# A change to a kernel

A Trainium2 kernel in raw Bass. Each change is traced through the code before it is run; then its result is given, and at the end why.

## The inputs

From the reference program:

~~~python
D_MODEL = 1024
BATCH = 1
SEQ = 512
DEPTH = 2
N_MIXERS = 2
HEAD_DIM = 64
ROPE_THETA = 10000.0
NORM_EPS = 1e-6
Q_BLOCK = 128
NSA_Q_HEADS = D_MODEL // HEAD_DIM
NSA_KV_HEADS = 4
NSA_GROUP = NSA_Q_HEADS // NSA_KV_HEADS
CMP_BLOCK = 32
CMP_STRIDE = 16
CMP_HIDDEN = 4 * HEAD_DIM
SEL_BLOCK = 64
SEL_TOPK = 8
SEL_Q_CHUNK = 32
NSA_WINDOW = 512
NSA_IN = NSA_Q_HEADS * HEAD_DIM + 6 * NSA_KV_HEADS * HEAD_DIM + 3 * NSA_Q_HEADS
SWA_Q_HEADS = D_MODEL // HEAD_DIM
SWA_KV_HEADS = 2
SWA_GROUP = SWA_Q_HEADS // SWA_KV_HEADS
SWA_WINDOW = 128
SWA_IN = SWA_Q_HEADS * HEAD_DIM + 2 * SWA_KV_HEADS * HEAD_DIM
MLP_HIDDEN = 4 * D_MODEL
DEPTH_2 = 1
GRID_W = 64
MEM_LEN = 256
HG_HEADS = 8
HG_DIM = 128
HG_WIDTH = HG_HEADS * HG_DIM
HG_CHUNK = 64
NA_HEADS = 8
NA_DIM = 64
NA_WIDTH = NA_HEADS * NA_DIM
NA_KH = 8
NA_KW = 16
CA_HEADS = 4
CA_DIM = 128
CA_WIDTH = CA_HEADS * CA_DIM
N_BRANCH = 3
D_FF = 2816
CONV_W = 3
EPS = 1e-6
F_FLOOR = 1e-12
MASK_NEG = -1e30
def setup_inputs(seed=0):
    out = dict(first_inputs(seed))
    for name, value in second_inputs(seed + 1).items():
        if name != "x":
            out[name + "_2"] = value
    return out
def setup_inputs(seed=0):
    import zlib
    import numpy as np
    out = dict(_drawn_inputs(seed))
    spreads = {}
    factors = {'nsa_phi_b1': 8.0,
     'nsa_phi_b2': 4.521,
     'swa_sinks': 5.165,
     'norm_mix_2': 8.0,
     'hg_gnorm_2': 8.0,
     'na_rpb_2': 30.488,
     'mem_norm_2': 8.0,
     'norm_ffn_2': 7.258,
     'conv_b_2': 39.517,
     'norm_final_2': 7.889}
    for name, (base, spread) in spreads.items():
        noise = np.random.default_rng([zlib.crc32(name.encode()), seed]).standard_normal(out[name].shape)
        drawn = base * np.exp(spread * noise) if base else spread * noise
        out[name] = __import__('jax').numpy.asarray(drawn.astype(out[name].dtype))
    for name, factor in factors.items():
        out[name] = (out[name] * factor).astype(out[name].dtype)
    return out
~~~

## The kernel

This version passes the check below. Parts that the changes do not touch are left out, as marked.

~~~python
import itertools
from contextlib import ExitStack
import numpy as np
import concourse.bass as bass
# ... lines 5 to 10 stand in the diff
AX = mybir.AxisListType
P = 128
S = 512
D = 1024
NT = S // P
DC = D // P
HD = 64
FFC = 2816 // P
GC = FFC // 2
NCMP = (S - 32) // 16 + 1
EPS = 1e-6
NEG = -1e30
# ... lines 23 to 26 left out
def constant_tables():
    p = np.arange(P)
    parts = {}
    parts["ident"] = np.eye(P)
    parts["ones"] = np.ones((P, P))
    rot = np.zeros((P, P))
    for m in range(P):
        if m % HD < HD // 2:
            rot[m + HD // 2, m] = -1.0
        else:
            rot[m - HD // 2, m] = 1.0
    parts["rot"] = rot
# ... lines 39 to 46 stand in the diff
    for b in range(NT):
        parts[f"cmp{b}"] = np.where(np.arange(NCMP)[None] * 16 + 31 <= b * P + p[:, None], 0.0, NEG)
    parts["cmp_any"] = np.stack([(b * P + p >= 31) * 1.0 for b in range(NT)], 1)
    c = np.arange(64)
    start = np.clip(c - 8, 0, 48)
    col = np.where((c[None] >= start[:, None]) & (c[None] < start[:, None] + 16), 0.0, NEG)
    parts["na_cols"] = np.concatenate([col, col], 0)
    parts["eps"] = np.full((P, 1), EPS)
    parts["half_pi"] = np.full((P, 1), np.pi / 2)
    off, at = {}, 0
# ... lines 57 to 62 stand in the diff
        masks[:, n] = same & ((p[:, None] // h) % 2 != (p[None] // h) % 2)
    return np.concatenate([a.astype(np.float32) for a in parts.values()], 1), off, masks
# ... lines 65 to 71 left out
def build(nc, T, out):
    _, off, _ = constant_tables()
    ctx = ExitStack()
    def sb(name, shape, dt=F32, stack=None):
        return (stack or ctx).enter_context(nc.sbuf_tensor(name, shape, dt))
    sems = {}
    def sem(name):
        if name not in sems:
            sems[name] = ctx.enter_context(nc.semaphore(name))
        return sems[name]
    with ExitStack() as over:
        GATE = sb("GATE", [P, DC, S], F32, over)
    X = sb("X", [P, DC, S])
    x_spill = nc.dram_tensor("x_spill", (P, DC, S), F32, kind="Internal").ap()
# ... lines 86 to 97 stand in the diff
    zeros = sb("zeros", [P, 1])
    cosT = sb("cosT", [P, S])
    sinT = sb("sinT", [P, S])
    tmp = [sb(f"tmp{i}", [P, S]) for i in range(2)]
    with ExitStack() as over:
# ... lines 103 to 108 stand in the diff
    stat = [sb(f"stat_{n}", [P, 8]) for n in ("neg", "four", "sum", "inv")]
# ... lines 110 to 118 left out
    with ExitStack() as over:
        sc = [sb(f"sc{i}", [P, S], F32, over) for i in range(2)]
        pr = [sb(f"pr{i}", [P, S], F32, over) for i in range(4)]
        QS = [sb(f"QS{i}", [P, S], F32R, over) for i in range(2)]
        with ExitStack() as one:
            KS = sb("KS", [P, 2, S], F32, one)
            KW = sb("KW", [P, 2, S], F32, one)
            VS = sb("VS", [P, NT, 2 * P], F32, one)
# ... lines 127 to 134 left out
            BIAS = sb("BIAS", [P, NJ, 64], F32, one)
# ... lines 136 to 142 stand in the diff
        with ExitStack() as one:
# ... lines 144 to 147 left out
        VV = [sb(f"VV{i}", [P, NT, P], F32R, over) for i in range(2)]
# ... lines 149 to 174 left out
    PA = [bank("PA0"), bank("PA1")]
    with ExitStack() as over:
        ACCS = over.enter_context(nc.psum_tensor("ACCS", [P, 2 * S], F32))
    PS = [bank("PS0"), bank("PS1")]
    with ExitStack() as over:
        HTP = over.enter_context(nc.psum_tensor("HTP", [P, 2, S], F32))
    PT = [bank("PT0"), bank("PT1")]
# ... lines 182 to 188 stand in the diff
    panel_ready = sem("panel_ready")
    panel_free = sem("panel_free")
    phase = sem("phase")
    dchain = sem("dchain")
    achain = sem("achain")
    def sl(n, lo=0, hi=None):
        a, w = off[n]
        return cst[:, a + lo:a + (w if hi is None else hi)]
    ident, ones, rot = sl("ident"), sl("ones"), sl("rot")
    def view(name):
        return T[name].rearrange("(k p) n -> p k n", p=P)
    def panel(w, k0, kc, n0):
        h = (kc + 1) // 2
        return [(lambda r, a=a, b=b: r[:, a:b, :], w[:, k0 + a:k0 + b, bass.ds(n0, P)])
                for a, b in ((0, h), (h, kc))]
    w_nsa, w_nsao, w_swa, w_swao = view("nsa_w_in"), view("nsa_w_out"), view("swa_w_in"), view("swa_w_out")
    w_up = [T["mlp_w_up"][l].rearrange("(k p) n -> p k n", p=P) for l in range(2)]
# ... lines 206 to 208 left out
    w_up2, w_dn2 = view("w_up_2"), view("w_down_2")
    def pair(w, n0, gap):
# ... lines 211 to 223 stand in the diff
    run(2, DC, lambda i: panel(w_nsa, 0, DC, D + 512 + i * P))
    run(2, DC, lambda i: panel(w_nsa, 0, DC, D + 1024 + i * P))
# ... lines 226 to 228 left out
        run(4, DC, lambda i, gp=gp: pair(w_nsa, gp * 512 + i * HD, 256))
    run(1, DC, lambda i: [(lambda r: r[:, 0:4, 0:48], w_nsa[:, 0:4, D + 1536:D + 1584]),
                          (lambda r: r[:, 4:8, 0:48], w_nsa[:, 4:8, D + 1536:D + 1584])])
    OUT0 = {"nsa": count_panels()}
# ... lines 233 to 235 left out
    MLP0 = [count_panels()]
# ... lines 237 to 252 left out
    GATES0 = {}
    def branch_runs(x, n):
        GATES0[x] = count_panels()
# ... lines 256 to 264 left out
    run(4, DC, lambda i: panel(w_in2, 0, DC, 5 * D + 1536 + i * P))
# ... lines 266 to 276 stand in the diff
            for entry in RUNS:
# ... lines 278 to 281 left out
                if isinstance(entry[0], str):
                    if attend:
                        attend(entry[0], [(p + j, (p + j) % 2, k) for j, (k, _) in enumerate(entry[1])])
                    else:
                        for j, (k, loads) in enumerate(entry[1]):
                            emit(e, p + j, (p + j) % 2, k, loads)
# ... lines 288 to 307 stand in the diff
        [(T["ada_b"].rearrange("l (j p) -> (l j) p", p=P), 0)],
# ... lines 309 to 325 left out
    NORM_MIX, MEM_NORM, NORM_FFN, NORM_FINAL, GNORM, COND = 64, 72, 80, 88, 96, 97
# ... lines 327 to 339 left out
        hi, other = QS[h % 2][lo:lo + HD, :], QS[h % 2][HD - lo:P - lo, :]
# ... lines 341 to 343 left out
        hi = dst[0][near, :]
# ... lines 345 to 482 left out
        grp, bank = plan.groups[G], plan.turn_banks[j % len(plan.turn_banks)]
# ... lines 484 to 499 left out
    block = ctx.enter_context(nc.Block())
# ... lines 501 to 512 stand in the diff
    @block.gpsimd
# ... lines 514 to 530 stand in the diff
        c = Counts()
# ... lines 532 to 555 left out
    def _(pe):
# ... lines 557 to 561 left out
        def transposes(srcs, n=P, m=P, bank=None, need=None):
# ... lines 563 to 565 left out
            for b, a in enumerate(srcs):
# ... lines 567 to 588 stand in the diff
            for t in range(part * size, part * size + size):
                if t == 0:
                    if p >= 2:
                        pe.wait_ge(panel_free, p - 1)
# ... lines 593 to 604 left out
        def panel_half(p, half):
# ... lines 606 to 618 left out
            if half == 1:
                mm.then_inc(panel_ready, 1)
                c["panel"] += 1
        def first_pair(x, n):
            p, ready = c["panel"], c["normed"] - DC
            a, b = p % 2, 1 - p % 2
# ... lines 625 to 647 stand in the diff
            b = len(kcs)
            if c["fresh"]:
# ... lines 650 to 662 stand in the diff
            u, r = c["turned"], c["copied"]
# ... lines 664 to 666 left out
            pe.matmul(PT[u % 2][:, :], rot, tmp[r % 2][:, :], start=True, stop=True).then_inc(sem("turned"), 1)
            c["turned"] += 1
            c["copied"] += 1
        def turn(bank=None):
# ... lines 671 to 674 left out
        def project(posts, x, N=S, first=None, between=None):
# ... lines 676 to 689 left out
        def col_sums(n, N=S, bank=PS[0]):
# ... lines 691 to 697 left out
        def row_sums(N=S, bank=PS[0]):
# ... lines 699 to 720 left out
        def spread(N=S, bank=PS[1]):
# ... lines 722 to 730 stand in the diff
        def attention(which):
# ... lines 732 to 802 left out
            else:
# ... lines 804 to 810 stand in the diff
# ... lines 811 to 819 left out
        def column_pairs(n):
            def pair(k):
# ... lines 822 to 825 left out
                if k == DC - 1:
# ... lines 827 to 832 stand in the diff
# ... lines 833 to 889 left out
# ... lines 890 to 896 stand in the diff
        summed_rows()
        norm_phase()
        project([rotate, turn] + [rotate] * 8, H)
# ... lines 900 to 906 stand in the diff
# ... lines 907 to 976 left out
# ... lines 977 to 982 stand in the diff
        c["normed"] += DC
        c["fresh"] = 1
        def turn_out(k):
# ... lines 986 to 992 stand in the diff
# ... lines 993 to 998 left out
    def _(act):
# ... lines 1000 to 1004 left out
        def link(ins):
            c["chain"] += 1
            ins.then_inc(achain, 1)
            act.wait_ge(achain, c["chain"])
        def aux(dst, src, name):
            act.dma_start(dst, src).then_inc(sem(name), 16)
        def squares(src, n, N=S, taken=None):
            for k in range(n):
                r = c["squares"]
                if r >= 2:
                    act.wait_ge(sem("square_used"), r - 1)
                if taken is not None:
                    act.wait_ge(sem("turned_taken"), taken + k + 1)
                if c["x_ready"]:
                    act.wait_ge(sem("x_ready"), c["x_ready"] + k + 1 - DC)
# ... lines 1020 to 1028 stand in the diff
                act.wait_ge(panel_free, p0 + k + 1)
                act.activation(tmp[4 + r % 2][:], src(k), ACT.Square).then_inc(sem("squared"), 1)
# ... lines 1031 to 1033 left out
            act.wait_ge(sem("square_used"), c["squares"])
# ... lines 1035 to 1038 left out
        def inverse_root(sums=PS[0], dst=PS[1], N=S, done="rms"):
            link(act.activation(tmp[3][:, 0:N], sums[:, 0:N], ACT.Ln, bias=sl("eps"), scale=1.0 / D))
            act.activation(dst[:, 0:N], tmp[3][:, 0:N], ACT.Exp, scale=-0.5).then_inc(sem(done), 1)
        def root(N=S, bank=PS[0]):
            act.activation(roots[:, 0:N // P], bank[:, 0:N // P], ACT.Sqrt, bias=sl("eps"), scale=1.0 / D).then_inc(sem("rooted"), 1)
        def scale_hi(dst, n, scale, shift, N=S):
# ... lines 1045 to 1054 left out
        zero_col = zeros[:, 0:1]
        def attention(which, before=None):
# ... lines 1057 to 1115 left out
        def mod_load(m):
            if m >= DC + 2:
                act.wait_ge(sem("mod_acc"), m - 1)
            act.dma_start(AD1[:, m % 2], ada_piece(m)).then_inc(sem(f"mod_loaded{m % 2}"), 16)
# ... lines 1120 to 1125 left out
        def mlp(l):
            if l == 0:
                mod_load(3 * DC)
# ... lines 1129 to 1145 stand in the diff
            act.wait_ge(sem("h_lo"), c["normed"])
        def norm(scale, shift):
            c["x_ready"] += DC
# ... lines 1149 to 1159 stand in the diff
            for src, row in c_tiles[r]:
# ... lines 1161 to 1174 left out
        squares(xs, DC, taken=DC + 4)
# ... lines 1176 to 1218 left out
        phase_end()
# ... lines 1220 to 1226 stand in the diff
        phase_end()
# ... lines 1228 to 1230 left out
        act.wait_ge(sem("rpb_eight"), 16)
# ... lines 1232 to 1238 stand in the diff
        norm(col1(NORM_MIX), None)
        def gate_sigmoid(h, j):
            p = HG0 + 5 * h
            act.wait_ge(panel_ready, p + j + 1)
            if j == 1 and h:
                act.wait_ge(panel_free, p)
# ... lines 1245 to 1331 left out
        for k in range(DC):
            act.wait_ge(sem("merged"), k + 1)
            act.activation(H[0][:, k, :], PA[(GATES0["ca"] + DC + k) % 2][:], ACT.Copy).then_inc(sem("merged_hi"), 1)
            if k + 2 < DC:
# ... lines 1336 to 1346 stand in the diff
        panel_squares(xs, OUT0["ffn"], weigh)
# ... lines 1348 to 1356 left out
    def _(dve):
# ... lines 1358 to 1362 left out
        def link(ins):
            c["chain"] += 1
            ins.then_inc(dchain, 1)
            dve.wait_ge(dchain, c["chain"])
        def taken(use, bank=None):
# ... lines 1368 to 1371 left out
        def split_out(dst, k, src, N=S, last=None):
            link(dve.tensor_copy(dst[0][:, k, 0:N], src))
            return dve.tensor_tensor(dst[1][:, k, 0:N], src, dst[0][:, k, 0:N].bitcast(F32), ALU.subtract)
        def panel_here():
# ... lines 1376 to 1381 stand in the diff
            if r >= 2:
                dve.wait_ge(sem("turned"), c["turned"])
            dve.tensor_scalar(tmp[r % 2][:, 0:N], pa[:, 0:N], scale, None, ALU.mult).then_inc(sem("copied"), 1)
# ... lines 1385 to 1393 left out
        def take_blocks(dst, nb=NT, bank=None):
            taken(lambda bank: dve.tensor_copy(dst, bank[:, 0:nb * P].rearrange("p (b n) -> p b n", b=nb)[:, :, 0:dst.shape[-1]]), bank)
        def project(items, N=S, between=None):
# ... lines 1397 to 1412 left out
        def rstd(N=S):
# ... lines 1414 to 1419 left out
        def norm(src, dst, n=DC, N=S, inverse=PS[1]):
            for i in range(n + 1):
                if i < n:
                    r = c["normed"]
                    if r >= 2:
                        dve.wait_ge(sem("h_full"), r - 1)
                    dve.tensor_tensor(tmp[r % 2][:, 0:N], src(i), inverse[:, 0:N], ALU.mult).then_inc(sem("normed"), 1)
                    c["normed"] += 1
# ... lines 1428 to 1434 stand in the diff
            c["rms"] += 1
# ... lines 1436 to 1440 left out
                dve.scalar_tensor_tensor(X[:, k, :], tmp[4 + k % 2][:], coef(k), X[:, k, :], ALU.mult, ALU.add).then_inc(sem("x_ready"), 1)
            c["squares"] += DC
        def add_square():
# ... lines 1444 to 1450 left out
            else:
# ... lines 1452 to 1459 stand in the diff
                else:
                    dve.tensor_tensor(dst[:, k, :], pa[:], dst[:, k, :], ALU.add).then_inc(panel_free, 1)
                if k < DC - 1:
                    add_square()
                if after and k:
                    after(k - 1)
            c["squares"] += 1
            if after:
                after(DC - 1)
        def attention(which, before=None):
# ... lines 1470 to 1545 left out
        def out_split(n):
            for k in range(n):
                c["of"] += 1
                dve.wait_ge(sem("of_hi"), c["of"])
# ... lines 1550 to 1566 stand in the diff
                w = ADA_FIRST[k]
# ... lines 1568 to 1578 left out
        def mod_apply(n):
# ... lines 1580 to 1582 left out
            for t, m in enumerate((1, 2, 4, 5)):
                if m // 2 == g:
                    link(dve.scalar_tensor_tensor(coefA[:, l, t, :], modT[:, l, m * 8:m * 8 + 8], 1.0,
# ... lines 1586 to 1591 stand in the diff
                else:
                    dve.tensor_tensor(Y[:, k, :], pa[:], Y[:, k, :], ALU.add).then_inc(panel_free, 1)
                if k == 0 and g:
                    mod_apply(2 + g)
# ... lines 1596 to 1615 stand in the diff
                    collect_squared(False, Y)
# ... lines 1617 to 1628 left out
        link(dve.tensor_scalar(tmp[1][:], tmp[0][:], sl("inv"), None, ALU.mult))
# ... lines 1630 to 1658 left out
        xs = lambda k: X[:, k, :]
        coef = lambda l, t: (lambda k: coefA[:, l, t, k:k + 1])
        dve.wait_ge(sem("inverse"), 2)
        norm(xs, H, inverse=tmp[2])
# ... lines 1663 to 1697 left out
        phase_end()
# ... lines 1699 to 1708 stand in the diff
        norm(xs, H)
        project([("rope", KS[:, 0, :], 1.0), ("turn", VS[:, :, 0:P], 1.0)] + [("rope", Y[:, k, :], HD ** -0.5) for k in range(8)])
        phase_end()
# ... lines 1712 to 1721 stand in the diff
        norm(xs, H)
        pview = lambda bank: bank[:].rearrange("p (b n) -> p b n", b=NT)
        def take_level(h, lv, r):
# ... lines 1725 to 1728 left out
            if lv == 0:
                ins = dve.tensor_tensor(diag, pview(PS[r % 2]), ident.rearrange("p (a n) -> p a n", a=1).broadcast_to([P, NT, P]), ALU.mult)
# ... lines 1731 to 1782 left out
                    def total(i, t=HTP):
                        return t[:].rearrange("p a (g s n) -> p a g s n", g=g, s=2)[:, :, :, i, 0:1]
# ... lines 1785 to 1833 left out
        for k in range(DC):
            pa = gated(k)
# ... lines 1836 to 1842 left out
        for k in range(DC):
            pa = gated(k)
# ... lines 1845 to 1866 stand in the diff
# ... lines 1867 to 1884 left out
    consts, _, masks = constant_tables()
# ... lines 1886 to 1907 left out
~~~

## The check

Each version is built for the chip and then run in the instruction-level simulator with its race detector on. The run must end, and the outputs must be finite and agree with the reference within bounds. A version can fail by a data race, a semaphore race, a deadlock, NaN or inf, wrong values, a read of memory that it has not written, or a refusal by the build. The simulator fills memory that was never written with NaN and refuses most reads of bytes that still belong to an earlier tile.

## Change 1, to the kernel above

~~~diff
--- before.py
+++ after.py
@@ -5,6 +5,8 @@
 from concourse import mybir
 F32 = mybir.dt.float32
 F32R = mybir.dt.float32r
+F16 = mybir.dt.float16
+BF16 = mybir.dt.bfloat16
 I32 = mybir.dt.int32
 ACT = mybir.ActivationFunctionType
 ALU = mybir.AluOpType
@@ -39,8 +41,7 @@
     inv = (1.0 / (10000.0 ** (np.arange(0, HD, 2) / HD)).astype(np.float32)).astype(np.float32)
     parts["inv"] = inv[p % (HD // 2)][:, None]
     key = np.arange(S)
-    for b in range(NT):
-        parts[f"causal{b}"] = np.where(key[None, :(b + 1) * P] <= b * P + p[:, None], 0.0, NEG)
+    parts["causal"] = np.where(key[None] <= (NT - 1) * P + p[:, None], 0.0, NEG)
     j = np.arange(P)
     parts["band"] = np.concatenate([np.where(j[None] > p[:, None], 0.0, NEG),
                                     np.where(j[None] <= p[:, None], 0.0, NEG)], 1)
@@ -57,6 +58,8 @@
     for n, a in parts.items():
         off[n] = (at, a.shape[1])
         at += a.shape[1]
+    for b in range(NT):
+        off[f"causal{b}"] = (off["causal"][0] + (NT - 1 - b) * P, (b + 1) * P)
     masks = np.zeros((P, 7, P), np.int32)
     for n, h in enumerate(LEVELS[:7]):
         same = p[:, None] // (2 * h) == p[None] // (2 * h)
@@ -86,12 +89,16 @@
     with ExitStack() as over:
         ADAH = sb("ADAH", [P, 4, ADA_N], F32, over)
     with ExitStack() as over:
+        H16 = [sb(f"H16_{i}", [P, DC, S], F16, over) for i in range(2)]
+        WH_mlp = sb("WH_mlp", [P, 2, 2, DC, P], F16, over)
+        RAWX_mlp = sb("RAWX_mlp", [P, 2, DC, P], F32, over)
+    with ExitStack() as over:
         KEPT = [sb(f"KEPT{i}", [P, DC, S], F32, over) for i in range(2)]
     H = [sb(f"H{i}", [P, DC, S], F32R) for i in range(2)]
     Y = sb("Y", [P, DC, S])
     RAW = sb("RAW", [P, 2, GC, P])
     W = [sb(f"W{i}", [P, 2, GC, P], F32R) for i in range(2)]
-    cst = sb("cst", [P, sum(w for _, w in off.values())])
+    cst = sb("cst", [P, constant_tables()[0].shape[1]])
     cols = sb("cols", [P, 4, P])
     modT = sb("modT", [P, 2, 48])
     coefA = sb("coefA", [P, 2, 4, DC])
@@ -103,6 +110,14 @@
         TURN0 = sb("TURN0", [P, 4, S], F32R, over)
     tmp += [sb(f"tmp{i}", [P, S]) for i in range(2, 6)]
     small = sb("small", [P, 16])
+    ones16 = sb("ones16", [P, P], BF16)
+    wsq = sb("wsq", [P, 8])
+    wroot, hroot = sb("w_root", [P, 8], I32), sb("h_root", [P, 1], I32)
+    wscale, winv = (sb(f"w_{n}", [P, 8]) for n in ("scale", "inv"))
+    hbound = sb("hbound", [P, 18])
+    hscale = sb("hscale", [P, 3])
+    hcoef = sb("hcoef", [P, 2, DC])
+    taps = sb("taps", [P, 2, 3])
     sinks = sb("sinks", [P, 2, 16])
     roots = sb("roots", [P, 8])
     peak4, sum4 = (sb(f"{n}4", [P, 2, NT]) for n in ("peak", "sum"))
@@ -136,7 +151,15 @@
     with ExitStack() as over:
         sb("A_lower", [P, DC, S], F32, over)
         HK = sb("hg_K", [P, 2, S], F32, over)
+    with ExitStack() as over:
+        sb("A_whole", [P, 2 * GC * S - DC * P // 2], F32, over)
+        JUNK_mlp = sb("JUNK_mlp", [P, DC, P], BF16, over)
     A = [sb(f"A{i}", [P, GC, S], F32R) for i in range(2)]
+    with ExitStack() as over:
+        WH_ffn = sb("WH_ffn", [P, 2, 2, DC, P], F16, over)
+        JUNK_ffn = sb("JUNK_ffn", [P, DC, P], BF16, over)
+        sb("OT_upper", [P, NT * D - DC * P // 2], F32, over)
+        RAWX_ffn = sb("RAWX_ffn", [P, 2, DC, P], F32, over)
     KM = sb("KM", [P, 4, 256])
     VM = sb("VM", [P, 2, S])
     with ExitStack() as over:
@@ -182,7 +205,7 @@
     with ExitStack() as over:
         ACCO = over.enter_context(nc.psum_tensor("ACCO", [P, 2 * S], F32))
     PO = [bank("PO0"), bank("PO1")]
-    w_loaded = [sem("w_loaded0"), sem("w_loaded1")]
+    w_loaded = [sem(f"w_loaded{i}") for i in range(4)]
     w_hi = sem("w_hi")
     w_hi_used = sem("w_hi_used")
     w_split = sem("w_split")
@@ -211,13 +234,16 @@
         return [(lambda r: r[:, 0:DC, 0:HD], w[:, :, bass.ds(n0, HD)]),
                 (lambda r: r[:, 0:DC, HD:P], w[:, :, bass.ds(n0 + gap, HD)])]
     RUNS = []
-    def run(n, kc, *specs):
+    HALVED = set()
+    def run(n, kc, *specs, half=False):
+        if half:
+            HALVED.update(range(count_panels(), count_panels() + n * len(specs)))
         RUNS.append((n, kc, specs))
     def count_panels():
         return sum(len(e[1]) if isinstance(e[0], str) else e[0] * len(e[2]) for e in RUNS if not isinstance(e, str))
     def mlp_runs(l):
         for g in range(4):
-            run(8, DC, lambda i, g=g: panel(w_up[l], 0, DC, g * D + i * P))
+            run(8, DC, lambda i, g=g: panel(w_up[l], 0, DC, g * D + i * P), half=True)
             run(8, DC, lambda i, g=g: panel(w_dn[l], g * DC, DC, i * P))
     run(8, DC, lambda i: panel(w_kv2, 0, DC, i * P))
     run(4, DC, lambda i: panel(w_nsa, 0, DC, D + i * P))
@@ -266,11 +292,31 @@
     branch_runs("ca", 2)
     OUT0["mix"] = count_panels()
     run(8, DC, lambda i: panel(w_out2, 0, DC, i * P))
+    FFN0 = count_panels()
     for g in range(2):
         run(GC, DC, lambda i, g=g: panel(w_up2, 0, DC, (g * GC + i) * P),
-            lambda i, g=g: panel(w_up2, 0, DC, (FFC + g * GC + i) * P))
+            lambda i, g=g: panel(w_up2, 0, DC, (FFC + g * GC + i) * P), half=True)
         OUT0["ffn"] = count_panels()
         run(8, GC, lambda i, g=g: panel(w_dn2, g * GC, GC, i * P))
+    PANELS = count_panels()
+    HALF = [p in HALVED for p in range(PANELS)]
+    ORDER = [sum(HALF[:p]) for p in range(PANELS)]
+    SLOT = [p % 4 if HALF[p] else p % 2 for p in range(PANELS)]
+    USES = [sum(SLOT[q] == SLOT[p] for q in range(p + 1)) for p in range(PANELS)]
+    PRIOR = [max((q for q in range(p) if SLOT[q] == SLOT[p]), default=None) for p in range(PANELS)]
+    REGION_FREE = {MLP0[0]: OUT0["nsa"] + 1, MLP0[1]: OUT0["swa"] + 1, FFN0: GATES0["ca"] + DC + 1}
+    def halved(p):
+        return p < PANELS and HALF[p]
+    def raw(p):
+        if SLOT[p] < 2:
+            return RAW[:, SLOT[p]]
+        return (RAWX_ffn if p >= FFN0 else RAWX_mlp)[:, SLOT[p] - 2]
+    def limb(p, x):
+        if HALF[p]:
+            return (WH_ffn if p >= FFN0 else WH_mlp)[:, x, p % 2]
+        return W[x][:, p % 2]
+    def col(t, p):
+        return t[:, ORDER[p] % 8:ORDER[p] % 8 + 1]
     def walk(emit, attend=None):
         def go(e):
             p = 0
@@ -288,20 +334,9 @@
                     p += len(entry[1])
                     continue
                 n, kc, specs = entry
-                b = len(specs)
-                kcs = kc if isinstance(kc, tuple) else (kc,) * b
-                u = 1 if b % 2 == 0 else 2
-                loops = n // u if p >= 2 and n // u >= 2 else 0
-                if loops:
-                    with e.Fori(0, loops) as i:
-                        for t in range(u):
-                            for j in range(b):
-                                q = t * b + j
-                                emit(e, i * (u * b) + (p + q), (p + q) % 2, kcs[j], specs[j](i * u + t))
-                    p += loops * u * b
-                for t in range(loops * u, n):
-                    for j in range(b):
-                        emit(e, p, p % 2, kcs[j], specs[j](t))
+                for t in range(n):
+                    for spec in specs:
+                        emit(e, p, p % 2, kc, spec(t))
                         p += 1
         return go
     c_tiles = [tile for tile in (
@@ -501,12 +536,14 @@
     @block.sync
     def _(sp):
         def load(e, p, s, kc, loads):
-            if not isinstance(p, int) or p >= 2:
-                e.wait_ge(w_split, p - 1)
+            if PRIOR[p] is not None:
+                e.wait_ge(w_split, PRIOR[p] + 1)
                 e.sem_inc(sem("load_go"), 1)
+            if p in REGION_FREE:
+                e.wait_ge(panel_ready, REGION_FREE[p])
             for dst, src in loads:
-                e.dma_start(dst(RAW[:, s]), src).then_inc(w_loaded[s], 16)
-            if isinstance(p, int) and p == 1:
+                e.dma_start(dst(raw(p)), src).then_inc(w_loaded[SLOT[p]], 16)
+            if p == 1:
                 for m in range(DC):
                     e.dma_start(ADA_FIRST[m], ada_piece(m)).then_inc(sem(f"ada_first{m}"), 16)
         walk(load)(sp)
@@ -514,17 +551,22 @@
     def _(pool):
         pool.memset(zeros[:], 0.0).then_inc(sem("zeros_set"), 1)
         pool.wait_ge(sem("zeros_set"), 1)
+        pool.memset(ones16[:], 1.0).then_inc(sem("ones16_set"), 1)
         def split_hi(e, p, s, kc):
-            if not isinstance(p, int) or p >= 2:
+            if p >= 2:
                 e.wait_ge(w_hi_used, p - 1)
-            e.wait_ge(w_loaded[s], ((p - s) * 16) + 32 if not isinstance(p, int) else (p // 2 + 1) * 32)
-            e.tensor_tensor(W[0][:, s, 0:kc], RAW[:, s, 0:kc], zeros[:, 0:1].rearrange("p (a b) -> p a b", b=1).broadcast_to([P, kc, P]),
+            if HALF[p]:
+                e.wait_ge(sem("w_scaled"), ORDER[p] + 1)
+            else:
+                e.wait_ge(w_loaded[SLOT[p]], 32 * USES[p])
+            e.tensor_tensor(limb(p, 0)[:, 0:kc], raw(p)[:, 0:kc], zeros[:, 0:1].rearrange("p (a b) -> p a b", b=1).broadcast_to([P, kc, P]),
                             ALU.add).then_inc(w_hi, 1)
         def split_lo(e, p, s, kc):
             e.wait_ge(w_hi, p + 1)
-            if not isinstance(p, int) or p >= 2:
+            if p >= 2:
                 e.wait_ge(panel_ready, p - 1)
-            e.tensor_tensor(W[1][:, s, 0:kc], RAW[:, s, 0:kc], W[0][:, s, 0:kc].bitcast(F32), ALU.subtract).then_inc(w_split, 1)
+            hi = limb(p, 0)[:, 0:kc]
+            e.tensor_tensor(limb(p, 1)[:, 0:kc], raw(p)[:, 0:kc], hi if HALF[p] else hi.bitcast(F32), ALU.subtract).then_inc(w_split, 1)
         def split(e, p, s, kc, loads):
             split_hi(e, p, s, kc)
             split_lo(e, p, s, kc)
@@ -567,22 +609,32 @@
                 mm = pe.transpose((bank or PT[u % 2])[0:n, b * m:b * m + m], a, ident[0:m, 0:m])
             mm.then_inc(sem("turned"), 1)
             c["turned"] += 1
+        def total(p):
+            if halved(p):
+                pe.wait_ge(sem("w_squared"), ORDER[p] + 1)
+                pe.matmul(col(PT[0], p), ones16[:], col(wsq, p).bitcast(BF16)[:, 1:2], start=True, stop=True).then_inc(sem("w_total"), 1)
+        def total_bound():
+            c["bound"] += 1
+            pe.wait_ge(sem("h_bound"), c["bound"])
+            pe.matmul(PT[1][:, 0:1], ones, hbound[:, 16:17], start=True, stop=True).then_inc(sem("h_total"), 1)
         def panel_mm(p, s, kc, x, n=S, need=None, between=None):
-            if not isinstance(p, int) or p >= 2:
+            w0, w1 = limb(p, 0), limb(p, 1)
+            if p >= 2:
                 pe.wait_ge(panel_free, p - 1)
             pe.wait_ge(w_hi, p + 1)
             for k in range(kc):
                 hi, lo = x[0][:, k, 0:n], x[1][:, k, 0:n]
                 if need:
                     need(k)
-                pe.matmul(PA[s][:, 0:n], W[0][:, s, k], hi, start=(k == 0), stop=False)
-                mm = pe.matmul(PA[s][:, 0:n], W[0][:, s, k], lo, start=False, stop=False)
+                pe.matmul(PA[s][:, 0:n], w0[:, k], hi, start=(k == 0), stop=False)
+                mm = pe.matmul(PA[s][:, 0:n], w0[:, k], lo, start=False, stop=False)
             mm.then_inc(w_hi_used, 1)
+            total(p + 3)
             pe.wait_ge(w_split, p + 1)
             for k in range(kc):
                 if between:
                     between(k)
-                mm = pe.matmul(PA[s][:, 0:n], W[1][:, s, k], x[0][:, k, 0:n], start=False, stop=(k == kc - 1))
+                mm = pe.matmul(PA[s][:, 0:n], w1[:, k], x[0][:, k, 0:n], start=False, stop=(k == kc - 1))
             mm.then_inc(panel_ready, 1)
         def panel_part(p, part, parts):
             s, size = p % 2, 3 * DC // parts
@@ -625,23 +677,26 @@
             if p >= 2:
                 pe.wait_ge(panel_free, p)
             pe.wait_ge(w_split, p + 2)
+            total(p + 3)
+            w0, w1 = {a: limb(p, 0), b: limb(p + 1, 0)}, {a: limb(p, 1), b: limb(p + 1, 1)}
             for k in range(DC):
                 hi, lo, last = x[0][:, k, 0:n], x[1][:, k, 0:n], k == DC - 1
                 pe.wait_ge(sem("h_hi"), ready + k + 1)
                 for s in (a, b):
-                    pe.matmul(PA[s][:, 0:n], W[0][:, s, k], hi, start=(k == 0), stop=False)
+                    pe.matmul(PA[s][:, 0:n], w0[s][:, k], hi, start=(k == 0), stop=False)
                 if not last:
-                    pe.matmul(PA[a][:, 0:n], W[1][:, a, k], hi, start=False, stop=False)
+                    pe.matmul(PA[a][:, 0:n], w1[a][:, k], hi, start=False, stop=False)
                 pe.wait_ge(sem("h_lo"), ready + k + 1)
                 for s in (a, b):
-                    mm = pe.matmul(PA[s][:, 0:n], W[0][:, s, k], lo, start=False, stop=False)
+                    mm = pe.matmul(PA[s][:, 0:n], w0[s][:, k], lo, start=False, stop=False)
                     if last:
                         mm.then_inc(w_hi_used, 1)
                     if last and s == a:
-                        pe.matmul(PA[a][:, 0:n], W[1][:, a, k], hi, start=False, stop=True).then_inc(panel_ready, 1)
+                        pe.matmul(PA[a][:, 0:n], w1[a][:, k], hi, start=False, stop=True).then_inc(panel_ready, 1)
             for k in range(DC):
-                mm = pe.matmul(PA[b][:, 0:n], W[1][:, b, k], x[0][:, k, 0:n], start=False, stop=(k == DC - 1))
+                mm = pe.matmul(PA[b][:, 0:n], w1[b][:, k], x[0][:, k, 0:n], start=False, stop=(k == DC - 1))
             mm.then_inc(panel_ready, 1)
+            total(p + 4)
             c["fresh"] = 0
             c["panel"] += 2
         def panels(n, kcs, x, N=S, between=None):
@@ -650,13 +705,7 @@
                 first_pair(x, N)
                 n -= 2
             p = c["panel"]
-            body = b if b % 2 == 0 else 2 * b
-            loops = n // body if p >= 2 and n // body >= 2 else 0
-            if loops:
-                with pe.Fori(0, loops) as i:
-                    for q in range(body):
-                        panel_mm(i * body + (p + q), (p + q) % 2, kcs[q % b][0], kcs[q % b][1] or x, N)
-            for q in range(loops * body, n):
+            for q in range(n):
                 panel_mm(p + q, (p + q) % 2, kcs[q % b][0], kcs[q % b][1] or x, N, between=between)
             c["panel"] += n
         def rotate():
@@ -722,9 +771,11 @@
             c["spread"] += 1
             pe.wait_ge(sem("diagonal"), c["spread"])
             pe.matmul(bank[:, 0:N], ones, tmp[3][:, 0:N], start=True, stop=True).then_inc(sem("spread"), 1)
-        def out_panels(kc):
+        def out_panels(kc, bound=False):
             p, n = c["panel"], c["of"]
             panel_mm(p, p % 2, kc, A, need=lambda k: pe.wait_ge(sem("of_lo"), n + k + 1))
+            if bound:
+                total_bound()
             c["panel"] += 1
             c["of"] += kc
             panels(7, [(kc, None)], A)
@@ -804,7 +855,7 @@
                 c["pt_lo"] += n
         def mlp(ada=False):
             for g in range(4):
-                panels(8, [(DC, None)], H)
+                panels(8, [(DC, None)], H16)
                 p = c["panel"]
                 panel_mm(p, p % 2, DC, A, need=lambda k: pe.wait_ge(panel_free, p - 8 + k + 1),
                          between=column_pairs(2 + g) if ada and g else None)
@@ -827,6 +878,7 @@
                     mm.then_inc(sem("mod_cols"), 1)
             return pair
         pe.wait_ge(sem("consts_loaded"), 16)
+        pe.wait_ge(sem("ones16_set"), 1)
         pe.wait_ge(sem("loaded_rows"), 16 * sum(len(t) for t in c_tiles))
         for r in range(4):
             transposes([KM[0:c_rows[r], r, 0:P]], m=c_rows[r])
@@ -890,7 +942,7 @@
         phase_end()
         attention("nsa")
         phase_end()
-        out_panels(DC)
+        out_panels(DC, True)
         summed_rows()
         norm_phase()
         mlp(True)
@@ -900,7 +952,7 @@
         phase_end()
         attention("swa")
         phase_end()
-        out_panels(DC)
+        out_panels(DC, True)
         summed_rows()
         norm_phase()
         mlp()
@@ -977,6 +1029,7 @@
         out_panels(4)
         p = c["panel"]
         panel_mm(p, p % 2, DC, H, need=lambda k: pe.wait_ge(panel_free, p - 8 + k + 1))
+        total_bound()
         c["panel"] += 1
         panels(7, [(DC, None)], H)
         summed_rows()
@@ -986,7 +1039,7 @@
             pe.wait_ge(sem("weighted"), k + 1)
             transposes([Y[:, k, b * P:b * P + P] for b in range(NT)])
         for g in range(2):
-            panels(2 * GC, [(DC, None)], H)
+            panels(2 * GC, [(DC, None)], H16)
             for k in range(DC):
                 p = c["panel"]
                 panel_mm(p, p % 2, GC, A, need=(lambda i: pe.wait_ge(sem("inner"), g * GC + i + 1)) if k == 0 else None)
@@ -1020,9 +1073,22 @@
                 act.activation(tmp[r % 2][:, 0:N], src(k), ACT.Square).then_inc(sem("squared"), 1)
                 c["squares"] += 1
             act.wait_ge(sem("square_used"), c["squares"])
+        def tick(p):
+            if halved(p + 4):
+                q = p + 4
+                act.wait_ge(w_loaded[SLOT[q]], 32 * USES[q])
+                if ORDER[q]:
+                    act.wait_ge(sem("w_squared"), ORDER[q])
+                act.activation((JUNK_ffn if q >= FFN0 else JUNK_mlp)[:], raw(q)[:, 0:DC], ACT.Square, scale=2.0 ** -15,
+                               accum_out=col(wsq, q)).then_inc(sem("w_squared"), 1)
+            if halved(p + 3):
+                q = p + 3
+                act.wait_ge(sem("w_scale"), ORDER[q] + 1)
+                act.activation(raw(q)[:, 0:DC], raw(q)[:, 0:DC], ACT.Identity, bias=zero_col, scale=col(wscale, q)).then_inc(sem("w_scaled"), 1)
         def panel_squares(src, p0, weigh=None):
             act.preload_act_table_set("sqrt_and_others" if weigh else "natural_log_exp_and_others")
             for k in range(DC):
+                tick(p0 + k)
                 r = c["squares"]
                 if r >= 2:
                     act.wait_ge(sem("square_used"), r - 1)
@@ -1129,17 +1195,19 @@
                 mod_load(3 * DC + 1)
             for g in range(4):
                 p0, n0 = MLP0[l] + 16 * g, 8 * (4 * l + g)
-                with act.Fori(0, 4) as i:
-                    for q in range(2):
-                        s = (p0 + q) % 2
-                        hi = A[0][:, bass.ds(i * 2 + q, 1), :].rearrange("p a n -> p (a n)")
-                        act.wait_ge(panel_ready, i * 2 + (p0 + q + 1))
-                        act.activation(tmp[q][:], PA[s][:], ACT.Relu).then_inc(sem("mlp_relu"), 1)
-                        act.wait_ge(sem("mlp_relu"), i * 2 + (n0 + q + 1))
-                        act.activation(hi, tmp[q][:], ACT.Square).then_inc(sem("mlp_hi"), 1)
+                for i in range(8):
+                    p = p0 + i
+                    tick(p)
+                    act.wait_ge(panel_ready, p + 1)
+                    act.activation(tmp[i % 2][:], PA[p % 2][:], ACT.Relu, scale=col(winv, p)).then_inc(sem("mlp_relu"), 1)
+                    act.wait_ge(sem("mlp_relu"), n0 + i + 1)
+                    act.activation(A[0][:, i, :], tmp[i % 2][:], ACT.Square).then_inc(sem("mlp_hi"), 1)
+                for k in range(8):
+                    if g < 3:
+                        tick(p0 + 8 + k)
+                    if l == 0 and g < 3 and DC * (3 + g) + 2 + k < 6 * DC:
+                        mod_load(DC * (3 + g) + 2 + k)
                 if l == 0 and g < 3:
-                    for m in range(DC * (3 + g) + 2, min(DC * (4 + g) + 2, 6 * DC)):
-                        mod_load(m)
                     mod_copy(3 + g)
         def apply(scale, shift, dst=H, N=S):
             scale_hi(dst, DC, scale, shift, N)
@@ -1149,11 +1217,21 @@
             squares(xs, DC)
             inverse_root()
             apply(scale, shift)
+        def half_norm():
+            c["x_ready"] += DC
+            squares(xs, DC)
+            inverse_root()
+            half_apply()
+        def half_apply():
+            c["bound"] += 1
+            act.wait_ge(sem("h_scaled"), c["bound"])
+            apply(hcol(0), hcol(1), H16)
         xs = lambda k: X[:, k, :]
         ys = lambda k: Y[:, k, :]
         coef = lambda l, t: (lambda k: coefA[:, l, t, k:k + 1])
         mod = lambda l, t: (lambda k: modT[:, l, t * 8 + k:t * 8 + k + 1])
         col1 = lambda a: (lambda k: cols[:, 1, a + k:a + k + 1])
+        hcol = lambda a: (lambda k: hcoef[:, a, k:k + 1])
         aux(cst[:], T["consts"], "consts_loaded")
         aux(tmp[5][:].bitcast(I32), T["positions"][0:1, :].broadcast_to([P, S]), "positions_loaded")
         for r in range(4):
@@ -1220,7 +1298,7 @@
         out_split(8)
         aux(T["rpb_rows"][:, 0:8], T["rpb"].rearrange("h (j o) w -> (h j) o w", o=1).broadcast_to([8 * 15, 8, RPB_W]), "rpb_eight")
         panel_squares(ys, OUT0["nsa"])
-        norm(coef(0, 2), mod(0, 3))
+        half_norm()
         mlp(0)
         panel_squares(ys, MLP0[0] + 56)
         norm(coef(1, 0), mod(1, 0))
@@ -1232,7 +1310,7 @@
         aux(T["rpb_rows"][:, 8:64].rearrange("r (m o) w -> r m (o w)", o=8),
             T["rpb_rows"][:, 0:8].rearrange("r (m o) w -> r m (o w)", m=1).broadcast_to([8 * 15, 7, 8 * RPB_W]), "rpb_repeated")
         panel_squares(ys, OUT0["swa"])
-        norm(coef(1, 2), mod(1, 3))
+        half_norm()
         aux(lmask[:], T["lmask"], "lmask_loaded")
         mlp(1)
         panel_squares(ys, MLP0[1] + 56)
@@ -1336,11 +1414,17 @@
                 open_gate(k + 2)
         act.dma_start(X[:], x_spill).then_inc(sem("x_back"), 16)
         panel_squares(xs, OUT0["mix"])
-        apply(col1(NORM_FFN), None)
+        half_apply()
         for g in range(2):
+            p0 = FFN0 + g * (2 * GC + DC)
             for k in range(GC):
+                tick(p0 + 2 * k)
                 act.wait_ge(sem("conv_a"), g * GC + k + 1)
                 act.activation(tmp[2 + k % 2][:], tmp[k % 2][:], ACT.Gelu_apprx_tanh).then_inc(sem("gelu"), 1)
+                tick(p0 + 2 * k + 1)
+            if g == 0:
+                for k in range(DC):
+                    tick(p0 + 2 * GC + k)
         def weigh(k):
             act.activation(Y[:, k, :], X[:, k, :], ACT.Identity, bias=zero_col, scale=cols[:, 1, NORM_FINAL + k:NORM_FINAL + k + 1]).then_inc(sem("weighted"), 1)
         act.wait_ge(sem("inner"), 2 * GC)
@@ -1376,6 +1460,32 @@
             dve.wait_ge(panel_ready, c["panel"] + 1)
             c["panel"] += 1
             return PA[(c["panel"] - 1) % 2]
+        def half_root(half, of):
+            link(dve.tensor_scalar(half, of.bitcast(I32), 24, None, ALU.logical_shift_right))
+        def tick(p):
+            if halved(p + 3):
+                q = p + 3
+                dve.wait_ge(sem("w_total"), ORDER[q] + 1)
+                half_root(col(wroot, q), col(PT[0], q))
+                link(dve.tensor_scalar(col(winv, q).bitcast(I32), col(wroot, q), hscale[:, 2:3], 2.0 ** 23, ALU.add, ALU.mult))
+                dve.tensor_scalar(col(wscale, q).bitcast(I32), col(wroot, q), 189.0, -(2.0 ** 23), ALU.subtract, ALU.mult).then_inc(sem("w_scale"), 1)
+        def bound(A, B):
+            link(dve.scalar_tensor_tensor(hbound[:, 0:8], A, 2.0 * 33.0 ** 2 * 2.0 ** -30, A, ALU.mult, ALU.mult))
+            if B is not None:
+                link(dve.scalar_tensor_tensor(hbound[:, 8:16], B, 2.0 * 2.0 ** -30, B, ALU.mult, ALU.mult))
+                link(dve.tensor_tensor(hbound[:, 0:8], hbound[:, 0:8], hbound[:, 8:16], ALU.add))
+            dve.tensor_reduce(hbound[:, 16:17], hbound[:, 0:8], AX.X, ALU.max).then_inc(sem("h_bound"), 1)
+        def bounded(A, B):
+            c["bound"] += 1
+            dve.wait_ge(sem("h_total"), c["bound"])
+            half_root(hroot[:], PT[1][:, 0:1])
+            link(dve.tensor_scalar(hscale[:, 1:2].bitcast(I32), hroot[:], 189.0, -(2.0 ** 23), ALU.subtract, ALU.mult))
+            link(dve.tensor_scalar(hscale[:, 2:3], hroot[:], 3.0, None, ALU.add))
+            link(dve.tensor_scalar(hcoef[:, 0, :], A, hscale[:, 1:2], None, ALU.mult))
+            if B is None:
+                dve.tensor_scalar(hcoef[:, 1, :], A, 0.0, None, ALU.mult).then_inc(sem("h_scaled"), 1)
+            else:
+                dve.tensor_scalar(hcoef[:, 1, :], B, hscale[:, 1:2], None, ALU.mult).then_inc(sem("h_scaled"), 1)
         def copy_panel(scale, N=S):
             pa = panel_here()
             r = c["copied"]
@@ -1428,7 +1538,8 @@
                 if i >= 1:
                     r = c["h_lo"]
                     dve.wait_ge(sem("h_full"), r + 1)
-                    dve.tensor_tensor(dst[1][:, i - 1, 0:N], tmp[4 + r % 2][:, 0:N], dst[0][:, i - 1, 0:N].bitcast(F32),
+                    hi = dst[0][:, i - 1, 0:N]
+                    dve.tensor_tensor(dst[1][:, i - 1, 0:N], tmp[4 + r % 2][:, 0:N], hi if dst is H16 else hi.bitcast(F32),
                                       ALU.subtract).then_inc(sem("h_lo"), 1)
                     c["h_lo"] += 1
         def inverse_here():
@@ -1452,8 +1563,11 @@
                 ins = dve.tensor_tensor(PS[1][:] if k < DC - 2 else tmp[2][:], PS[1][:], x[:], ALU.add)
             ins.then_inc(sem("square_used"), 1)
             c["squares"] += 1
-        def collect_squared(first, dst, after=None):
+        def collect_squared(first, dst, after=None, limits=None):
             for k in range(DC):
+                if limits and k == 2:
+                    bounded(*limits)
+                tick(c["panel"])
                 pa = panel_here()
                 if first:
                     dve.tensor_copy(dst[:, k, :], pa[:]).then_inc(panel_free, 1)
@@ -1550,17 +1664,13 @@
                 dve.tensor_tensor(A[1][:, k, :], OF[:, k, :], A[0][:, k, :].bitcast(F32), ALU.subtract).then_inc(sem("of_lo"), 1)
         def collect(n, first, into=None):
             dst = Y if into is None else into
-            p0 = c["panel"]
-            with dve.Fori(0, n // 2) as i:
-                for q in range(2):
-                    s = (p0 + q) % 2
-                    d = dst[:, bass.ds(i * 2 + q, 1), :].rearrange("p a n -> p (a n)")
-                    dve.wait_ge(panel_ready, i * 2 + (p0 + q + 1))
-                    if first:
-                        dve.tensor_copy(d, PA[s][:]).then_inc(panel_free, 1)
-                    else:
-                        dve.tensor_tensor(d, PA[s][:], d, ALU.add).then_inc(panel_free, 1)
-            c["panel"] += n
+            for k in range(n):
+                tick(c["panel"])
+                pa = panel_here()
+                if first:
+                    dve.tensor_copy(dst[:, k, :], pa[:]).then_inc(panel_free, 1)
+                else:
+                    dve.tensor_tensor(dst[:, k, :], pa[:], dst[:, k, :], ALU.add).then_inc(panel_free, 1)
         def mod_step(m):
             n, k = m // DC, m % DC
             if n == 0:
@@ -1586,6 +1696,7 @@
                                                   cols[:, 1, (l * 4 + t) * 8:(l * 4 + t) * 8 + 8], ALU.add, ALU.mult))
         def collect_ada(g):
             for k in range(DC):
+                tick(c["panel"])
                 pa = panel_here()
                 if g == 0:
                     dve.tensor_copy(Y[:, k, :], pa[:]).then_inc(panel_free, 1)
@@ -1596,20 +1707,17 @@
                 mod_step((3 + g) * DC + k)
         def mlp(ada=False):
             for g in range(4):
-                p0, n0 = c["panel"], c["mlp"]
-                with dve.Fori(0, 4) as i:
-                    for q in range(2):
-                        s = (p0 + q) % 2
-                        hi = A[0][:, bass.ds(i * 2 + q, 1), :].rearrange("p a n -> p (a n)")
-                        lo = A[1][:, bass.ds(i * 2 + q, 1), :].rearrange("p a n -> p (a n)")
-                        n = i * 2 + (n0 + q + 1)
-                        dve.wait_ge(sem("mlp_relu"), n)
-                        dve.scalar_tensor_tensor(PA[s][:], PA[s][:], 0.0, tmp[q][:], ALU.max, ALU.mult).then_inc(sem("mlp_square"), 1)
-                        dve.wait_ge(sem("mlp_square"), n)
-                        dve.wait_ge(sem("mlp_hi"), n)
-                        dve.tensor_tensor(lo, PA[s][:], hi.bitcast(F32), ALU.subtract).then_inc(panel_free, 1)
-                c["panel"] += 8
-                c["mlp"] += 8
+                for i in range(8):
+                    p = c["panel"]
+                    tick(p)
+                    pa, n = PA[p % 2], c["mlp"] + 1
+                    dve.wait_ge(sem("mlp_relu"), n)
+                    dve.scalar_tensor_tensor(pa[:], pa[:], col(winv, p), tmp[i % 2][:], ALU.mult, ALU.mult).then_inc(sem("mlp_square"), 1)
+                    dve.wait_ge(sem("mlp_square"), n)
+                    dve.wait_ge(sem("mlp_hi"), n)
+                    dve.tensor_tensor(A[1][:, i, :], pa[:], A[0][:, i, :].bitcast(F32), ALU.subtract).then_inc(panel_free, 1)
+                    c["panel"] += 1
+                    c["mlp"] += 1
                 if g == 3:
                     if ada:
                         mod_apply(5)
@@ -1699,10 +1807,12 @@
         attention("nsa")
         phase_end()
         out_split(8)
-        collect_squared(True, Y)
+        limits = (coefA[:, 0, 2, :], modT[:, 0, 24:32])
+        bound(*limits)
+        collect_squared(True, Y, limits=limits)
         residual(coef(0, 1))
         inverse_here()
-        norm(xs, H)
+        norm(xs, H16)
         mlp(True)
         residual(coef(0, 3))
         inverse_here()
@@ -1712,10 +1822,12 @@
         attention("swa")
         phase_end()
         out_split(8)
-        collect_squared(True, Y)
+        limits = (coefA[:, 1, 2, :], modT[:, 1, 24:32])
+        bound(*limits)
+        collect_squared(True, Y, limits=limits)
         residual(coef(1, 1))
         inverse_here()
-        norm(xs, H)
+        norm(xs, H16)
         mlp()
         residual(coef(1, 3))
         inverse_here()
@@ -1845,22 +1957,27 @@
             dve.tensor_tensor(pa[:], pa[:], Y[:, k, :], ALU.add).then_inc(sem("merged"), 1)
             dve.wait_ge(sem("merged_hi"), k + 1)
             dve.tensor_tensor(H[1][:, k, :], pa[:], H[0][:, k, :].bitcast(F32), ALU.subtract).then_inc(panel_free, 1)
+        limits = (cols[:, 1, NORM_FFN:NORM_FFN + DC], None)
+        bound(*limits)
         dve.wait_ge(sem("x_back"), 16)
-        collect_squared(False, X)
+        collect_squared(False, X, limits=limits)
         inverse_here()
-        norm(xs, H)
+        norm(xs, H16)
         for g in range(2):
-            def conv(pa, dst, ch):
-                w0, w1 = cols[:, 2, ch:ch + 1], cols[:, 2, 44 + ch:45 + ch]
-                w2, b = cols[:, 3, ch:ch + 1], cols[:, 3, 44 + ch:45 + ch]
-                link(dve.tensor_scalar(dst[:], pa[:], w1, b, ALU.mult, ALU.add))
-                link(dve.scalar_tensor_tensor(dst[:, 1:S], pa[:, 0:S - 1], w0, dst[:, 1:S], ALU.mult, ALU.add))
-                link(dve.scalar_tensor_tensor(dst[:, 0:S - 1], pa[:, 1:S], w2, dst[:, 0:S - 1], ALU.mult, ALU.add))
+            def conv(dst, ch, x):
+                p, w = c["panel"], taps[:, x]
+                tick(p)
+                link(dve.tensor_scalar(w[:, 0:2], cols[:, 2, ch:ch + 45:44], col(winv, p), None, ALU.mult))
+                link(dve.tensor_scalar(w[:, 2:3], cols[:, 3, ch:ch + 1], col(winv, p), None, ALU.mult))
+                pa, b = panel_here(), cols[:, 3, 44 + ch:45 + ch]
+                link(dve.tensor_scalar(dst[:], pa[:], w[:, 1:2], b, ALU.mult, ALU.add))
+                link(dve.scalar_tensor_tensor(dst[:, 1:S], pa[:, 0:S - 1], w[:, 0:1], dst[:, 1:S], ALU.mult, ALU.add))
+                link(dve.scalar_tensor_tensor(dst[:, 0:S - 1], pa[:, 1:S], w[:, 2:3], dst[:, 0:S - 1], ALU.mult, ALU.add))
                 dve.nop().then_inc(panel_free, 1)
             for k in range(GC):
-                conv(panel_here(), tmp[k % 2], g * GC + k)
+                conv(tmp[k % 2], g * GC + k, 0)
                 dve.nop().then_inc(sem("conv_a"), 1)
-                conv(panel_here(), tmp[4], FFC + g * GC + k)
+                conv(tmp[4], FFC + g * GC + k, 1)
                 dve.wait_ge(sem("gelu"), g * GC + k + 1)
                 link(dve.tensor_tensor(tmp[5][:], tmp[4][:], tmp[2 + k % 2][:], ALU.mult))
                 split_out(A, k, tmp[5][:]).then_inc(sem("inner"), 1)
~~~

### Trace

1. The hunks in order:
- `F16` and `BF16` are added.
- The `causal{b}` tables become windows of one `causal` table. `cst` takes its width from the array.
- `H16`, `WH_mlp` and `RAWX_mlp` overlay H. `JUNK_mlp` overlays the end of A. `WH_ffn`, `JUNK_ffn` and `RAWX_ffn` overlay KM, VM and what follows.
- Small tiles: `ones16`, `wsq`, `w_root`, `h_root`, `w_scale`, `w_inv`, `hbound`, `hscale`, `hcoef`, `taps`.
- `w_loaded` has four semaphores. `HALF`, `ORDER`, `SLOT`, `USES`, `PRIOR` and `REGION_FREE` are computed, and `walk` is unrolled.
- SP's load, and Pool's split to `limb(p, x)`.
- PE: `total` into PT[0], `total_bound` into PT[1], `panel_mm`, `first_pair`, `panels`.
- ACT: `tick`, unrolled MLP, `half_norm`, `half_apply`, FFN ticks.
- DVE: `tick`, `bound`, `bounded`, unrolled collects and MLP, and `conv` through `taps`.

2. Causal windows. Block b starts at column (3-b)*128 with width (b+1)*128. Column j there holds key j+(3-b)*128, compared with 384+p, so j <= b*128+p, the old test. The extra `off` entries are added after `at` is summed, and `cst` no longer sums them. `cst` shrinks by 768 floats (3072 B). The new small tiles need far less, so no space sum is needed.

3. Overlay sizes. H is 2*8*512*4 = 32768 B. H16 is 16384, WH_mlp 2*2*8*128*2 = 8192, RAWX_mlp 8192: exactly 32768. H16 covers H[0], the others H[1]. `A_whole` is (11264-512)*4 = 43008 B, and JUNK_mlp's 2048 B end at 45056, all of A. The junk is therefore A[1] row 10, and the MLP uses rows 0..7. In the FFN A is full, and the junk moves to the other overlay. WH_ffn's 8192 B equal KM (4096) plus VM (4096). The tenants behind VM are in left-out lines.

4. Can the loads overwrite a live H? `REGION_FREE` makes the load of MLP0[0] wait for `panel_ready` at OUT0["nsa"]+1, the first output panel. It reads A and comes after the attention's `phase_end`. SP's later loads queue behind that wait. Pool's WH writes wait `w_scaled`, which follows the load. For the FFN the wait is GATES0["ca"]+DC+1, the first panel that reads the attention output, so KM and VM are finished. H16 is written only after all the mix panels are free: `panel_squares` waits `panel_free` for each. Closed.

5. Slots and counts. Each panel has two DMAs, so a use adds 32. `USES` counts uses of the slot. `PRIOR` makes the reload wait until the previous user is split, so two uses never share the semaphore in flight. The Trainium skill's DMA page warns that a shared semaphore can pass early with two users in flight; this wait prevents it between uses, and both transfers of one use must reach the full 32.

6. Tick pipeline, first trip, M = MLP0[0]. ACT's `panel_squares` from M-8 gives square(M) at k=4, square(M+1) at k=5 before scale(M), and square(M+3) with scale(M+2) at k=7. PE's `total(M)` is in panel M-3, and DVE's tick for M is at k=5. `bounded` ran at k=2, so `hscale[:, 2:3]` is written first. `first_pair` at M does `total(M+3)` (squared at k=7) and at its end `total(M+4)`, squared by ACT's tick(M) in `mlp`. No link points back.

7. Could ACT's load wait close a cycle? tick(p) waits for load p+4. If p is halved, this needs split(p), which needs panel p-2. At a transition with slot below 2, `PRIOR` is at most p+2, whose split needs panel p. PE's panel p needs `w_squared` for p+3, given by ACT's tick(p-1). It also needs panel p-2 freed, which DVE does before tick(p). No cycle.

8. Middle trip, down group. ACT ticks p0+8+k, squaring up panels from k=4. `mod_load` of m = 8*(3+g)+2+k waits `mod_acc` m-1, DVE's step k, after DVE's tick at that panel. That tick needs `w_squared` p+3, already given. The g=2 bound stops at m=47. Group 3 has no halved successor.

9. FFN. ACT's tick(p0+2k) comes before the `conv_a` wait and squares p+4. DVE's second conv ticks p+1 and needs `total(p+4)`, so it proceeds. ACT then gives gelu and ticks p+1. At g=0 eight down ticks square the next group from k=4; at the end `halved` is false past PANELS. `cols[:, 2, ch:ch+45:44]` yields ch and ch+44, the old w0 and w1. Closed.

10. Column reuse. `col` cycles modulo 8. In the MLP DVE writes winv for p+16, the next on p's column, at tick(p+13), after ACT's Relu of p was awaited through `mlp_relu`. ACT rewrites wsq eight later, after `w_scale` of later panels implied PE's read. Closed.

11. Does anything order DVE's read of PT[0] for q against PE's `total(q+1)`? With p = q-3, ACT's tick(p) increments `w_squared` for q+1 before it waits `w_scale` for q. PE's panel p+1 needs only `panel_free` >= p, which precedes DVE's tick(p). So no semaphore orders them. The bytes are different columns, and the matmul with `start=True` clears bits but not data. The skill's PSUM page warns that engines in the same bank and quadrant at once collide even on disjoint columns. Before `total(q+1)` PE still issues 8 low matmuls of panel p and 16 high matmuls of p+1, each 512 columns, while DVE waits on `w_total` and reads one column. Actual overlap needs DVE to lag by several microseconds. This stays an exposure, not a certain failure.

12. Scale arithmetic. Shifting by 24 gives floor(E/2) of the sum of squares. The scale's exponent field is 189-root, a factor 2^(62-root), so the panel norm lands near 2^14, inside fp16. winv's exponent is root+hroot+3-127 = root+hroot-124, exactly the inverse of both scales. The products are multiples of 2^23 below 2^31, exact in fp32. The bf16 view `[:, 1:2]` takes the high half of the sum. `bound` uses 2*(33A)^2 + 2*B^2 >= (33A+B)^2, and the row norm limits a normalised element to 32. Two fp16 limbs keep about 22 bits. Values are safe.

13. MLP algebra: Relu(pa*winv) squared on ACT, and on DVE pa*winv*relu, the same square. A's limbs and the down panels stay unscaled. The pool subtraction reads `hi` as F16 for halved panels and a bitcast otherwise, and so does `norm`.

14. Operands. `ones16` and the moving operand are both bf16. `accum_out` is fp32 beside a bf16 junk output. GPSIMD touches only SBUF. `ones16` is awaited by PE through `ones16_set`. `total_bound` writes PT[1] after `h_bound`, and DVE reads after `h_total`. The bank of the `column_pairs` output, AD1's place, the branch run specs and the tenant under RAWX_ffn are left out, and no verdict rests on them.

15. Weighing: every wait has an earlier supplier, the overlays add up exactly and the scales invert. The riskiest new access is DVE's read of PT[0] beside PE's next total. Its bytes are kept apart by `t[:, ORDER[p] % 8:ORDER[p] % 8 + 1]`, and its time only by the intervening matmuls. The forecast is a pass, with a bank-level race as the main alternative.

Verdict before the run: it passes the check (chance of passing: 64 in 100).

### Result

The version failed with a data race.

~~~text
PsumBankConflict: PSUM bank conflict (core 0): PE WRITE(PT0) and the earlier DVE READ(PT0) both use PSUM bank 4, partitions 0-31, and nothing orders them: the earlier instruction is DVE instruction #918 and engine PE is only synchronized with DVE instructions through #916.
Prior Instruction I-23639 : DVE TensorScalarPtr wait:S[w_total]>=1 out=[dt.int32@w_root_set:[[8, 128], [1, 1]]] in=[dt.int32@PT0_set:[[512, 128], [1, 1]], 24] op0=AluOpType.logical_shift_right reverse0=False op1=AluOpType.bypass reverse1=False apply_transpose=False is_tensor_scalar_addr=False is_scalar_tensor_tensor=False is_tensor_tensor_scan=False negate_second_output=False  update:S[dchain]++1
Current Instruction I-7094 :  PE Matmult wait:S[w_squared]>=2 out=[dt.float32@PT0_set+1:[[512, 128], [1, 1]]] in=[dt.bfloat16@wsq_set+3:[[16, 128], [1, 1]], dt.bfloat16@ones16_set:[[128, 128], [1, 128]]] start_tensor_calc=True stop_tensor_calc=True tile_size=(128, 128) tile_position=(0, 0)  update:S[w_total]++1
~~~

## Trying a fix

Step 11 found this fault: the PE write to `PT0_set+1`, waiting `w_squared` >= 2, is `total` for the second halved panel; DVE #918 is the first one's shift, beyond #916. PE needs DVE's ordered `w_scale` count before each later total.

~~~diff
--- before.py
+++ after.py
@@ -612,4 +612,6 @@
         def total(p):
             if halved(p):
+                if ORDER[p]:
+                    pe.wait_ge(sem("w_scale"), ORDER[p])
                 pe.wait_ge(sem("w_squared"), ORDER[p] + 1)
                 pe.matmul(col(PT[0], p), ones16[:], col(wsq, p).bitcast(BF16)[:, 1:2], start=True, stop=True).then_inc(sem("w_total"), 1)
~~~

`half_root` waits its own `dchain` count before `w_scale` rises, so the read of PT[0] is over. At panel p the new wait needs DVE's tick(p-1), which needs only panel p-2 and the total issued in panel p-1. In `first_pair`, the second total needs tick(p), fed by the first. No cycle appears. The remaining risk is a second bank conflict around the left-out `column_pairs` output or overlay tenants; a pass is somewhat more likely. Chance of passing: 66 in 100.

The patched version passed the check.

The run confirms that ordering each later total behind the previous `w_scale` clears the conflict, with no deadlock; the patched version was not run on a chip. The patch cures the fault. It gives up PE's freedom to issue a total, and the low matmuls behind it, before DVE has set the previous scale. The forecast's "needs only panel p-2 and the total" is too narrow: `tick(p-1)` can also follow `mod_step`, `bounded` or the `gelu` wait. No other place to mend shows.

## Why change 1 failed

The deciding rule comes from the message: two engines in one PSUM bank and the same partitions must be ordered, even on different columns. In the kernel before the change PE wrote no totals, and its panel writes to `PA` waited for `panel_free`, given after the bank's use. The new totals had no such return count.

The PSUM page says a TensorE write that meets a VectorE read in one bank and quadrant raises `PSUM_COLLISION` and can return wrong data, disjoint columns included. A chip is harmed whenever the two overlap; how often that would happen is not run.

The trace in hindsight. Step 11 found the exact pair and the missing order, then went wrong in its close: "This stays an exposure, not a certain failure." It let the 8 low and 16 high matmuls between two totals stand in for a semaphore. The check judges order, not distance in time, so the missing wait was already the failure. Step 15 repeated the slip with "its time only by the intervening matmuls".

Step 11 also assumed that DVE is already waiting on `w_total` when the total lands. In the FFN, DVE frees the second panel of a pair with `dve.nop().then_inc(panel_free, 1)`, then waits for `gelu`, multiplies and runs `split_out` before its next `tick`. PE may start a further panel from that increment. That panel's 16 high matmuls then separate the increment from the next total, but nothing in the failing version fixes where DVE's later read falls. The margin there is thinner than claimed (not run); the patched version's wait closes it.

The count of 8 low and 16 high matmuls also fails after `first_pair`. Its `total(p + 4)` comes behind the low matmuls of panel p+1, so only the 16 high matmuls of panel p+2 stand between it and the next total.

The waits in `total`, `panel_mm` and ACT's `tick` showed the missing order before the run, and `first_pair` and DVE's FFN loop showed the thinner margins.

To carry over. When a change makes PE write a PSUM bank that DVE or ACT reads between the writes, check that a semaphore wait, or a chain of them, orders each read before the next write in that bank and quadrant. Disjoint columns or intervening matmuls do not replace it.
